# A change to a kernel

A Trainium2 kernel in raw Bass. Each change is traced through the code before it is run; then its result is given, and at the end why.

## The inputs

From the reference program:

~~~python
D_MODEL = 1024
BATCH = 1
SEQ = 256
DEPTH = 2
GRID_W = 64
N_HEADS = 16
HEAD_DIM = D_MODEL // N_HEADS
MAX_WIN_ROWS = 8
WIN_COLS = 16
COL_QBLOCK = 16
COL_BAND = COL_QBLOCK + WIN_COLS
NEG_INF = -1e30
CONV_WIDTH = 3
PEER_HEADS = 8
PEER_N_KEYS = 128
PEER_N_EXPERTS = PEER_N_KEYS * PEER_N_KEYS
PEER_TOPK = 16
PEER_KEY_DIM = 256
PEER_HALF_DIM = PEER_KEY_DIM // 2
PEER_TOK_CHUNK = 128
N_MIXERS = 2
RMS_EPS = 1e-6
HEAD_DIM_2 = 64
ROPE_THETA = 10000.0
NORM_EPS = 1e-6
Q_BLOCK = 128
NEG_INF_2 = -1e30
FORCE_SELECT = 1e9
NSA_HEADS = 8
NSA_KV_GROUPS = 2
NSA_HEADS_PER_GROUP = NSA_HEADS // NSA_KV_GROUPS
NSA_CMP_LEN = 32
NSA_CMP_STRIDE = 16
NSA_SEL_LEN = 64
NSA_SEL_TOPK = 16
NSA_WINDOW = 512
NSA_BRANCHES = 3
MOBA_HEADS = 8
MOBA_BLOCK = 256
MOBA_TOPK = 3
MEM_LEN = 256
MEM_HEADS = 4
RET_HEADS = 4
RET_QK_DIM = D_MODEL // RET_HEADS
RET_V_DIM = 2 * D_MODEL // RET_HEADS
RET_CHUNK = 128
NSA_Q_W = NSA_HEADS * HEAD_DIM_2
NSA_KV_W = NSA_KV_GROUPS * HEAD_DIM_2
def setup_inputs(seed=0):
    out = dict(first_inputs(seed))
    for name, value in second_inputs(seed + 1).items():
        if name != "x":
            out[name + "_2"] = value
    return out
def setup_inputs(seed=0):
    import zlib
    import numpy as np
    out = dict(_drawn_inputs(seed))
    spreads = {}
    factors = {'norm_ffn': 4.047,
     'l0_norm_g_2': 8.0,
     'l0_nsa_gate_b_2': 8.0,
     'l0_cmp_pe_k_2': 8.0,
     'l0_cmp_pe_v_2': 3.538,
     'l1_norm_g_2': 2.773,
     'l1_w_mem_kv_2': 3.07,
     'mem_norm_g_2': 8.0,
     'final_norm_g_2': 2.791}
    for name, (base, spread) in spreads.items():
        noise = np.random.default_rng([zlib.crc32(name.encode()), seed]).standard_normal(out[name].shape)
        drawn = base * np.exp(spread * noise) if base else spread * noise
        out[name] = jnp.asarray(drawn.astype(out[name].dtype))
    for name, factor in factors.items():
        out[name] = (out[name] * factor).astype(out[name].dtype)
    return out
~~~

## The kernel

This version passes the check below. Parts that the changes do not touch are left out, as marked.

~~~python
import math
from contextlib import ExitStack
import numpy as np
import concourse.bass as bass
from concourse import mybir
F32 = mybir.dt.float32
F32R = mybir.dt.float32r
BF16 = mybir.dt.bfloat16
U32 = mybir.dt.uint32
I32 = mybir.dt.int32
ALU = mybir.AluOpType
ACT = mybir.ActivationFunctionType
AX = mybir.AxisListType.X
P = 128
SEQ, D = 256, 1024
TT = SEQ // P
KT = D // P
# ... lines 18 to 22 left out
NA_HEADS, HEAD = 16, 64
PEER_HEADS, N_KEYS, TOPK = 8, 128, 16
# ... lines 25 to 46 left out
NORMS = ("attn", "peer0", "conv", "peer1", "mem", "even", "odd")
# ... lines 48 to 52 left out
E_PROJ, E_T, E_ROPED = 0, 8752, 13872
# ... lines 54 to 59 left out
O_DECAY = 22016
O_YT = O_ROPED
UNIT = 1024
UKT = 2
RAW, SPLIT = 4, 2
HALF = N_KEYS // 2
# ... lines 66 to 73 stand in the diff
        self.at = {}
        self.bank, self.turn, self.own = [], [], []
        self.filled, self.told = [0] * 8, [0] * 8
        self.next = {ring: 0 for ring in self.RINGS}
    def add(self, name, count=1, own=True, ring="all"):
        for _ in range(count):
            b = self.RINGS[ring][self.next[ring] % len(self.RINGS[ring])]
            self.next[ring] += 1
            self.at.setdefault(name, []).append(len(self.bank))
            self.bank.append(b)
            self.turn.append(self.filled[b])
            self.filled[b] += 1
            self.told[b] += own
            self.own.append(self.told[b] if own else None)
    def of(self, name, k=0):
        return self.at[name][k]
# ... lines 90 to 128 left out
def build(nc, d, out):
    ctx = ExitStack()
    with ctx:
# ... lines 132 to 147 left out
        resid = place("resid", [P, TT, D])
# ... lines 149 to 173 left out
        mem_in_T = parts("mem_in", E_T, KT)
        ev_out = parts("ev_out", E_YT, EVEN_OUT // P)
        od_out = parts("od_out", O_YT, ODD_OUT // P)
        x_in = [xh, xl]
# ... lines 178 to 182 left out
        second = place("second", [P, 2, N_KEYS, GROUP], BF16, at)
        at += 2 * 2 * N_KEYS * GROUP
# ... lines 185 to 191 left out
        def view(off, *shape):
            n = math.prod(shape)
            names = "abcd"[:len(shape)]
            v = arena[:, off:off + n]
            if len(shape) == 1:
                return v
            return v.rearrange(f"p ({' '.join(names)}) -> p {' '.join(names)}",
                               **{c: s for c, s in zip(names[1:], shape[1:])})
        def aux_view(off, *shape):
            n = math.prod(shape)
            names = "abcd"[:len(shape)]
            v = aux[:, off:off + n]
            if len(shape) == 1:
                return v
            return v.rearrange(f"p ({' '.join(names)}) -> p {' '.join(names)}",
                               **{c: s for c, s in zip(names[1:], shape[1:])})
        J = Jobs()
        units = []
        first_unit, chunk_end = {}, {}
        def weight(name, w, cols, order=None):
            first_unit[name], chunk_end[name] = len(units), []
# ... lines 213 to 218 left out
        def experts(layer):
            first_unit[f"up{layer}"] = len(units)
            units.extend([None] * N_KEYS)
            first_unit[f"down{layer}"] = len(units)
            units.extend([None] * N_KEYS)
        weight("qkv", d["attn_w_qkv"], 3 * D)
        weight("wo", d["attn_w_o"], D)
        weight("query0", d["peer_w_query"][0], 2048)
        experts(0)
        weight("conv_in", d["conv_w_in"], 3 * D, CONV_CHUNKS)
        weight("conv_out", d["conv_w_out"], D)
        weight("query1", d["peer_w_query"][1], 2048)
        experts(1)
        weight("mem0", d["l0_w_mem_kv_2"], 512)
        weight("mem1", d["l1_w_mem_kv_2"], 512)
        weight("even_in", d["l0_w_in_2"], EVEN_W)
        weight("even_out", d["l0_w_out_2"], D)
        weight("odd_in", d["l1_w_in_2"], ODD_W, ODD_CHUNKS)
        weight("odd_out", d["l1_w_out_2"], D)
        NA = attention_order(NA_HEADS)
        SEC = [("nsa_s", NSA_HEADS), ("nsa_w", NSA_HEADS), ("moba", MOBA_HEADS), ("mem_e", MEM_HEADS)]
        J.add("norm_attn", 4); J.add("qkv", 12, own=False); J.add("na", len(NA)); J.add("na_oT", 4); J.add("wo", 4, own=False)
# ... lines 241 to 247 stand in the diff
                if c < chunks:
                    J.add(name, 2, own=False, ring="projection")
                for u in range(KT // UKT):
                    for kind, k in plan.get((c, u), ()):
                        if kind in ("ev", "om"):
                            J.add(kind, len(head_step({"ev": EV, "om": OM}[kind], k)), ring="other")
                        elif kind == "ret_O":
                            J.add(kind, TT, ring="other")
                        elif kind in ("even_T", "hid", "kvc", "cmp_S", "cmp_T", "cmp_O", "odd_T", "ret_S"):
                            J.add(kind, ring="other")
        J.add("norm_even", 4)
        add_jobs("even_in", len(chunk_end["even_in"]), EVEN_PLAN)
        J.add("even_yT", 5); J.add("even_out", 4, own=False)
        J.add("norm_odd", 4)
        add_jobs("odd_in", len(ODD_CHUNKS), ODD_PLAN)
        J.add("odd_yT", 9); J.add("odd_out", 4, own=False)
        unit_of = {}
        for name, ends in chunk_end.items():
            for k, end in enumerate(ends):
                unit_of[J.of(name, 2 * k)] = unit_of[J.of(name, 2 * k + 1)] = end
# ... lines 268 to 271 left out
        def wait_filled(eng, j):
            if j in unit_of:
                eng.wait_ge(units_used, unit_of[j])
            else:
                eng.wait_ge(filled[J.bank[j]], J.own[j])
# ... lines 277 to 288 left out
        units_used = sem("units_used")
        x_whole, x_high, x_low = sem("x_whole"), sem("x_high"), sem("x_low")
        extra_loaded = {n: sem(f"{n}_loaded") for n in ("bias", "keys", "cmpw", "decay", "gain", "mem", "masks", "lanes")}
        residual_ready = sem("residual_ready")
        RES = {n: i + 1 for i, n in enumerate(("wo", "peer0", "conv", "peer1", "between", "even", "odd"))}
# ... lines 294 to 303 left out
        products, weighted = sem("router_products"), sem("experts_weighted")
        gelu_done = sem("gelu_done")
        g_high, g_low = sem("gated_high"), sem("gated_low")
# ... lines 307 to 320 left out
        def split_groups():
            order, n = {}, 0
            for name, count_ in (("norm_attn", 4), ("na_oT", 4), ("norm_peer0", 4), ("norm_conv", 4), ("conv", 4),
                                 ("norm_peer1", 4), ("norm_mem", 4), ("norm_even", 4), ("even_yT", 5),
# ... lines 325 to 328 left out
        XG = split_groups()
        s_buf = aux_view(0, 3, TT, SEQ)
        pT_buf = aux_view(1536, 2, 2, TT, P)
        gain_bc = aux_view(2560, D)
        causal = aux_view(3584, TT, SEQ)
        cmp_mask = aux_view(4096, 2, TT, 16)
# ... lines 335 to 341 stand in the diff
        EQ, EMQ, EMK, EEQ, EKC, EVC, EKS, EKW = 0, 4, 8, 12, 14, 15, 16, 18
        ev_proj = view(E_PROJ, TT, EVEN_W)
        od_proj = view(O_PROJ, TT, ODD_W)
        mem_kT = view(M_K, 2, 2, SEQ)
        mem_v = view(M_V, 2, TT, 256)
        oT = view(O_T, 18, SEQ)
# ... lines 348 to 369 left out
        na_v, na_o = view(L_V, TT, D), view(L_O, TT, D)
# ... lines 371 to 399 left out
        o_q, o_k = view(O_ROPED, TT, D), view(O_ROPED + 2048, TT, D)
# ... lines 401 to 420 left out
        NORM_ORDER = ("attn", "peer0", "conv", "peer1", "mem", "even", "odd")
        block = ctx.enter_context(nc.Block())
        @block.sync
        def _(sp):
            for t in range(TT):
                sp.dma_start(resid[:, t, :], d["x"][t * P:(t + 1) * P, :]).then_inc(x_loaded, 16)
            def load(n):
# ... lines 428 to 430 left out
                dst = raw[:, n % RAW, 0:kts * cols].rearrange("p (k n) -> p k n", k=kts)
                sp.dma_start(dst, src).then_inc(landed[n % RAW], 16)
            n = 0
            while n < len(units):
# ... lines 435 to 438 left out
                layer = 0 if n == first_unit["up0"] else 1
                for name in ("w_upT", "w_down"):
                    with sp.Fori(0, N_KEYS // RAW) as i:
                        for k in range(RAW):
                            sp.wait_ge(lo_ready, unit_wait(n + k - RAW + 1, i))
                            src = d[name][bass.ds(i * RAW + (layer * N_KEYS + k), 1)]
                            sp.dma_start(raw[:, (n + k) % RAW, :], src.rearrange("a p n -> p (a n)"))\
                                .then_inc(landed[(n + k) % RAW], 16)
                    n += N_KEYS
            sp.wait_ge(final_ready, 1)
            for t in range(TT):
                sp.dma_start(out[t * P:(t + 1) * P, :], resid[:, t, :]).then_inc(stored_out, 16)
            sp.wait_ge(stored_out, 16 * TT)
        @block.gpsimd
        def _(pool):
            def const(dst, src):
                pool.dma_start(dst, src).then_inc(const_loaded, 16)
            pool.dma_start(ident[:], d["c_ident"]).then_inc(norm_loaded, 16)
            pool.dma_start(gains[:], d["gains"]).then_inc(norm_loaded, 16)
            def row_scales():
                n = count("norm_p")
                pool.wait_ge(squared, 4 * n)
                pool.tensor_tensor(small[:, 4:6], small[:, 0:4:2], small[:, 1:4:2], ALU.add).then_inc(summed, 1)
                pool.wait_ge(summed, 2 * n - 1)
                pool.tensor_scalar(small[:, 4:6], small[:, 4:6], D * EPS, None, ALU.add).then_inc(summed, 1)
                pool.wait_ge(summed, 2 * n)
                pool.tensor_tensor(small[:, 6:8], small[:, 4:6], small[:, 58:60], ALU.pow).then_inc(row_scale, 1)
            pool.memset(small[:, 58:60], -0.5).then_inc(exponent, 1)
            pool.wait_ge(exponent, 1)
            row_scales()
            pool.dma_start(na_bias, d["na_bias"]).then_inc(extra_loaded["bias"], 16)
            const(iota[:], d["c_iota"].partition_broadcast(P))
            const(convw[:], d["conv_w"])
            const(pos_i[:], d["positions"])
            const(gate_b[:], d["gate_b"].partition_broadcast(P))
# ... lines 474 to 480 left out
            def dump(name):
                if DEBUG:
                    pool.wait_ge(residual_ready, 4 * RES[name])
                    pool.dma_start(d["dbg"][RES[name] - 1], resid[:]).then_inc(sem("dbg"), 16)
            for layer, done in enumerate(("wo", "conv")):
                row_scales()
                pool.dma_start(view(P_KEYS, HP, N_KEYS), d["keysT"][layer])\
                    .then_inc(extra_loaded["keys"], 16)
# ... lines 489 to 502 stand in the diff
            for kv in "kv":
                for g in range(NSA_GROUPS):
                    pool.dma_start(w1[kv][g * HEAD:(g + 1) * HEAD], d[f"w1_{kv}"])\
                        .then_inc(extra_loaded["cmpw"], 16)
            dump("between")
            row_scales()
            pool.dma_start(decay, d["c_decay"]).then_inc(extra_loaded["decay"], 16)
            pool.dma_start(gain_bc, d["final_norm"].partition_broadcast(P)).then_inc(extra_loaded["gain"], 16)
            dump("even")
            for n in range(TT * RET_HEADS):
                pool.wait_ge(ret_var, n + 1)
                pool.tensor_scalar(small[:, 4:5], ret_stats[:, n, 1:2], EPS, None, ALU.add).then_inc(ret_shifted, 1)
# ... lines 515 to 517 left out
            row_scales()
            dump("odd")
        @block.tensor
        def _(pe):
# ... lines 522 to 532 left out
            def split_ready(name, n):
                pe.wait_ge(x_low, XG[name] + n)
            def norm(name, src=resid):
                for g in range(4):
                    j = take(f"norm_{name}", g)
                    t, k0 = g % 2, (g // 2) * 4
                    if g < 2:
                        pe.wait_ge(scale_ready, 2 * NORM_ORDER.index(name) + t + 1)
                    for k in range(4):
                        last = pe.matmul(bank(j)[:, k * P:(k + 1) * P], lhsT=src[:, t, (k0 + k) * P:(k0 + k + 1) * P],
                                         rhs=scale[:, t, :], start=True, stop=True)
                    done(last, j)
            def norm_parts(name):
                return lambda k0: split_ready(f"norm_{name}", 2 if k0 < 4 else 4)
            def project(name, forms, lhs, tiles=KT, k=0, after=lambda u: None, ready=None):
                for form in forms:
                    js = [take(name, k), take(name, k + 1)]
                    k += 2
                    for k0 in range(0, tiles, UKT):
# ... lines 552 to 580 left out
                        last.then_inc(units_used, 1)
# ... lines 582 to 590 left out
            def attention(name, order, heads, base, some=None):
                for k in range(len(order)) if some is None else some:
# ... lines 593 to 606 left out
                    else:
                        wait_read(pe, J.of(name, order.index(("T", a))))
# ... lines 609 to 614 left out
            def peer(layer):
# ... lines 616 to 618 left out
                pe.wait_ge(extra_loaded["keys"], 16 * (layer + 1))
# ... lines 620 to 628 left out
                u0, d0 = first_unit[f"up{layer}"], first_unit[f"down{layer}"]
# ... lines 630 to 632 left out
                def up(t, i=0):
                    n, b = u0 + t, t % 2
                    w = [x[:, n % SPLIT, :].rearrange("p (k e) -> p k e", k=KT) for x in (wh, wl)]
                    if t >= 2 or not isinstance(i, int):
                        pe.wait_ge(gelu_done, unit_wait(N_KEYS * layer + t - 1, i))
# ... lines 638 to 643 left out
                    last.then_inc(units_used, 1)
                def down(t, i=0, start=False, stop=False):
                    n = d0 + t
                    g = [x[:, t % SPLIT, :] for x in (gh, gl)]
                    for part in range(2):
                        pe.wait_ge((hi_ready, lo_ready)[part], unit_wait(n + 1, i))
                        w = (wh, wl)[part][:, n % SPLIT, :]
                        for gp in range(2 - part):
                            if part == 0:
                                pe.wait_ge((g_high, g_low)[gp], unit_wait(N_KEYS * layer + t + 1, i))
                            for m in range(TT):
                                for h in range(2):
                                    last = pe.matmul(banks[4 + 2 * m + h][:, :], lhsT=g[gp][:, m * P:(m + 1) * P],
                                                     rhs=w[:, h * 512:(h + 1) * 512],
                                                     start=start and part == 0 and gp == 0, stop=stop and part == 1)
                    last.then_inc(units_used, 1)
                def router(half, q, i=0):
                    s, c0 = q // 2 % 2, q % 2 * 4
                    pe.wait_ge(onehots, i * 2 + (g0 + 32 * half + q // 2 + 1))
                    if half or q >= 2 or not isinstance(i, int):
                        pe.wait_ge(weighted, unit_wait(q0 + 64 * half + q - 1, i))
# ... lines 665 to 672 left out
                with pe.Fori(0, (HALF - 4) // 4) as i:
# ... lines 674 to 677 left out
                for t in range(TT):
                    j = take(f"idxT{layer}", t)
                    if t == 0:
                        pe.wait_ge(gelu_done, N_KEYS * layer + HALF + LEAD - 2)
# ... lines 682 to 692 left out
                with pe.Fori(1, (HALF - LEAD) // 4) as i:
# ... lines 694 to 696 left out
                for q in range(HALF - LEAD, HALF):
                    router(0, q)
                for k in range(4):
                    down(k, start=(k == 0))
                    router(1, k)
                with pe.Fori(1, HALF // 4) as i:
# ... lines 703 to 709 stand in the diff
                    down(t, stop=(t == N_KEYS - 1))
                unit[0] += 2 * N_KEYS
            def even_steps(c, u):
                for kind, k in EVEN_PLAN.get((c, u), ()):
                    if kind == "even_T":
                        g = EVEN_T_TILES[k]
                        if EVEN_ROPED[k]:
                            pe.wait_ge(roped, EVEN_ROPED[k])
                        for chunk in {7: (1,), 6: (7, 8)}.get(g, ()):
                            for t in range(TT):
                                wait_read(pe, J.of("even_in", 2 * chunk + t))
# ... lines 721 to 724 left out
                    elif kind == "hid":
                        j, r = take("hid", k), k * HEAD
                        if k == 0:
                            pe.wait_ge(extra_loaded["cmpw"], 64)
# ... lines 729 to 772 left out
                    elif kind == "ev":
                        for g in {0: (0, 1, 3), 8: (4,), 16: (5, 6, 7, 8), 24: (9,)}.get(k, ()):
                            wait_read(pe, J.of("even_T", g))
                        if k == 16 + LAG["O"]:
                            for j in (12, 13):
                                wait_read(pe, J.of("even_in", j))
# ... lines 779 to 815 left out
            norm("attn")
            project("qkv", "TTTTNN", x_in, ready=norm_parts("attn"))
# ... lines 818 to 822 left out
            for a in range(NA_HEADS):
                wait_read(pe, J.of("na", NA.index(("O", a))))
            transposes("na_oT", [[na_o[:, t, i * P:(i + 1) * P] for i in (2 * g, 2 * g + 1) for t in range(TT)]
                                 for g in range(4)], lambda k: None)
            project("wo", "NN", na_out, ready=lambda k0: split_ready("na_oT", k0 // 2 + 1))
            norm("peer0")
            peer(0)
            norm("conv")
            project("conv_in", "TTTTTT", x_in, ready=norm_parts("conv"))
# ... lines 832 to 838 stand in the diff
            for c in range(len(EVEN_CHUNKS) + 1):
                if c < len(EVEN_CHUNKS):
                    project("even_in", "N", x_in, k=2 * c, after=lambda u: even_steps(c, u), ready=norm_parts("even"))
                else:
                    even_steps(c, 0)
            pe.wait_ge(y_ready, 1)
# ... lines 845 to 847 left out
            norm("odd")
            for c in range(len(ODD_CHUNKS)):
                project("odd_in", "N", x_in, k=2 * c, after=lambda u: odd_steps(c, u), ready=norm_parts("odd"))
# ... lines 851 to 856 left out
        def _(act):
# ... lines 858 to 860 left out
            def evac(dst, j, src=None, func=ACT.Copy, scale=1.0):
                wait_filled(act, j)
                act.activation(dst, bank(j)[:, :] if src is None else src, func, scale=scale).then_inc(read[J.bank[j]], 1)
                wait_read(act, j)
            issued = [0]
            def high(n, i=0):
                kts, cols = (1, UNIT) if units[n] is None else units[n][1:]
                act.wait_ge(landed[n % RAW], i * 16 + 16 * (n // RAW + 1))
                if n >= SPLIT:
                    act.wait_ge(units_used, unit_wait(n - SPLIT + 1, i))
                act.activation(wh[:, n % SPLIT, 0:kts * cols], raw[:, n % RAW, 0:kts * cols], ACT.Copy)\
                    .then_inc(hi_ready, 1)
            def highs(end, ahead=SPLIT):
                while issued[0] < min(end + ahead, len(units)):
                    high(issued[0])
                    issued[0] += 1
            def split_x(name, dst, tiles_of=2, count_=4, whole=None):
                for g in range(count_):
                    n = XG[name] + g
                    if whole is None:
                        j = J.of(name, g)
                        wait_filled(act, j)
                        act.activation(dst[0][:, 2 * g:2 * g + 2, :].rearrange("p a b -> p (a b)"), bank(j)[:, :],
# ... lines 884 to 887 left out
            def norm_split(name, dst=x_in):
                t0 = NORM_ORDER.index(name) * 4
                def whole(g):
                    t, k0 = g % 2, (g // 2) * 4
                    return (t0 + g + 1, dst[0][:, k0:k0 + 4, t * P:(t + 1) * P],
                            x_tmp[:, g].rearrange("p (k q) -> p k q", k=4))
                split_x(f"norm_{name}", dst, whole=whole)
            def norm(src, ready, then=None):
                for p in range(4):
                    ready(p + 1)
                    c, t = p // 2, p % 2
                    act.activation(squares[:, p], src[:, t, c * 512:(c + 1) * 512], ACT.Square,
                                   accum_out=small[:, 2 * t + c:2 * t + c + 1]).then_inc(squared, 1)
                if then:
                    highs(first_unit[then])
            def attention(name, order, heads, base, some=None):
                for kind, a in order if some is None else [order[k] for k in some]:
# ... lines 905 to 915 left out
                    elif kind == "T":
                        evac(pT_buf[:, n % 2].rearrange("p a b c -> p (a b c)"), J.of(name, order.index(("T", a))))
            def peer(layer):
                norm_split(f"peer{layer}")
                qT = view(P_QT, HP, SEQ)
                for k in range(8):
                    highs(unit_of[J.of(f"query{layer}", k)])
                    evac(qT[:, 2 * k:2 * k + 2, :].rearrange("p a b -> p (a b)"), J.of(f"query{layer}", k))
                sc = view(P_SC, TT, HP, N_KEYS)
# ... lines 925 to 927 left out
                u0, d0 = first_unit[f"up{layer}"], first_unit[f"down{layer}"]
                assert issued[0] == u0 + SPLIT
                def gelu(t, i=0):
                    act.wait_ge(units_used, unit_wait(u0 + t + 1, i))
                    dst = acts[:, bass.ds(i * 4 + t, 1), :].rearrange("p a b -> p (a b)")
                    act.activation(dst, banks[t % 2][:, 0:SEQ], ACT.Gelu).then_inc(gelu_done, 1)
                def tiles(t0, t1):
                    with act.Fori(0, (t1 - t0) // 4) as i:
                        for k in range(4):
                            gelu(t0 + k, i)
                            high(u0 + t0 + k + SPLIT, i)
# ... lines 939 to 943 left out
                tiles(HALF + LEAD - 4, N_KEYS)
                def gated_high(t, i=0):
                    if t >= SPLIT or not isinstance(i, int):
                        act.wait_ge(units_used, unit_wait(d0 + t - SPLIT + 1, i))
                    src = acts[:, bass.ds(i * 4 + t, 1), :].rearrange("p a b -> p (a b)")
                    act.activation(gh[:, t % SPLIT, :], src, ACT.Copy).then_inc(g_high, 1)
                act.wait_ge(weighted, 128 * layer + 64)
                for t in range(SPLIT):
                    gated_high(t)
                with act.Fori(0, HALF // 4 - 1) as i:
                    for k in range(2, 6):
                        high(d0 + k, i)
                        gated_high(k, i)
                for t in range(HALF - 2, HALF):
# ... lines 958 to 971 stand in the diff
                        g = EVEN_T_TILES[k]
                        evac(eT[:, 2 * g:2 * g + 2, :].rearrange("p a b -> p (a b)"), J.of("even_T", k))
                    elif kind == "hid":
                        r, j = k * HEAD, J.of("hid", k)
                        evac(hid_sb[r:r + HEAD, :, 0:N_CMP], j,
                             bank(j)[r:r + HEAD, 0:32].rearrange("p (a n) -> p a n", a=2)[:, :, 0:N_CMP], ACT.Silu)
# ... lines 978 to 1003 left out
            def updated(name):
                return lambda p: act.wait_ge(residual_ready, 4 * (RES[name] - 1) + p)
            norm(resid, lambda p: act.wait_ge(x_loaded, 16 * TT), "qkv")
            norm_split("attn")
            for k in range(4):
                highs(unit_of[J.of("qkv", k)])
                evac(na_q[:, 2 * k:2 * k + 2, :].rearrange("p a b -> p (a b)"), J.of("qkv", k), scale=HEAD ** -0.5)
            for k in range(8, 12):
                c, t = (k - 8) // 2, k % 2
                highs(unit_of[J.of("qkv", k)])
# ... lines 1014 to 1016 left out
            highs(unit_of[J.of("wo", 3)], 0)
            norm(resid, updated("wo"), "query0")
            peer(0)
            norm(resid, updated("peer0"), "conv_in")
            norm_split("conv")
            cT = view(C_C, KT, SEQ)
            for h in range(2):
                for k in range(2):
                    j, i = J.of("conv_in", 6 * h + k), 4 * h + 2 * k
                    highs(unit_of[j])
                    evac(cT[:, i:i + 2, :].rearrange("p a b -> p (a b)"), j)
                highs(unit_of[J.of("conv_in", 6 * h + 4)])
                for g in range(2 * h, 2 * h + 2):
                    act.wait_ge(conv_ready, g + 1)
                    act.activation(conv_out[0][:, 2 * g:2 * g + 2], view(C_Y, KT, SEQ)[:, 2 * g:2 * g + 2], ACT.Copy)\
                        .then_inc(x_high, 1)
            highs(unit_of[J.of("conv_out", 3)], 0)
# ... lines 1034 to 1050 stand in the diff
            act.wait_ge(tables, 1)
            for c in range(len(EVEN_CHUNKS) + 1):
                for u in range(KT // UKT):
                    if c < len(EVEN_CHUNKS):
                        highs(first_unit["even_in"] + KT // UKT * c + u + 1)
                        if u == KT // UKT - 1:
                            n = min(CHUNK, EVEN_W - c * CHUNK)
                            for t in range(TT):
                                j = J.of("even_in", 2 * c + t)
# ... lines 1060 to 1062 left out
            highs(unit_of[J.of("even_out", 3)], 0)
            norm(resid, updated("even"), "odd_in")
            norm_split("odd")
            for c, cols in enumerate(ODD_CHUNKS):
                for u in range(KT // UKT):
                    highs(first_unit["odd_in"] + KT // UKT * c + u + 1)
# ... lines 1069 to 1073 left out
            highs(unit_of[J.of("odd_out", 3)])
            norm(resid, updated("odd"))
        @block.vector
        def _(dve):
# ... lines 1078 to 1088 left out
            def low(n, i=0):
                kts, cols = (1, UNIT) if units[n] is None else units[n][1:]
                dve.wait_ge(hi_ready, unit_wait(n + 1, i))
                tt(wl[:, n % SPLIT, 0:kts * cols], raw[:, n % RAW, 0:kts * cols],
                   wh[:, n % SPLIT, 0:kts * cols].bitcast(F32), ALU.subtract).then_inc(lo_ready, 1)
            def lows(end, ahead=SPLIT):
                while issued[0] < min(end + ahead, len(units)):
                    low(issued[0])
                    issued[0] += 1
            def split_low(name, dst, count_):
                for g in range(count_):
                    n, j = XG[name] + g, J.of(name, g)
                    dve.wait_ge(x_high, n + 1)
                    hi = dst[0][:, 2 * g:2 * g + 2, :].rearrange("p a b -> p (a b)")
                    lo = dst[1][:, 2 * g:2 * g + 2, :].rearrange("p a b -> p (a b)")
                    tell(tt(lo, bank(j)[:, :], hi.bitcast(F32), ALU.subtract), x_low, n + 1)
# ... lines 1105 to 1116 stand in the diff
                    wait_filled(dve, j)
                    gain = gains[:, i, k0:k0 + 4].unsqueeze(2).to_broadcast([P, 4, P])
                    tell(tt(x_tmp[:, g].rearrange("p (k q) -> p k q", k=4),
                            bank(j)[:, :].rearrange("p (k q) -> p k q", k=4), gain, ALU.mult), x_whole, w0 + g + 1)
                    read_out(dve.nop(), j)
                def lower(g):
                    t, k0 = g % 2, (g // 2) * 4
                    dve.wait_ge(x_high, x0 + g + 1)
                    tell(tt(dst[1][:, k0:k0 + 4, t * P:(t + 1) * P], x_tmp[:, g].rearrange("p (k q) -> p k q", k=4),
                            dst[0][:, k0:k0 + 4, t * P:(t + 1) * P].bitcast(F32), ALU.subtract), x_low, x0 + g + 1)
                whole(0)
                whole(1)
# ... lines 1129 to 1139 stand in the diff
                dve.wait_ge(extra_loaded["gain"], 16 * n)
                for c in range(2):
                    for t in range(TT):
                        r = resid[:, t, c * CHUNK:(c + 1) * CHUNK]
                        updated(stt(r, r, small[:, 6 + t:7 + t], gain_bc[:, c * CHUNK:(c + 1) * CHUNK], ALU.mult, ALU.mult))
            def updated(ins):
                tell(ins, residual_ready, count("residual"))
            def add_out(name):
                for k in range(4):
                    c, t = k // 2, k % 2
                    j = J.of(name, k)
                    lows(unit_of[j], SPLIT if c == 0 else 0)
                    wait_filled(dve, j)
                    r = resid[:, t, c * CHUNK:(c + 1) * CHUNK]
                    updated(tt(r, bank(j)[:, :], r, ALU.add))
                    read_out(dve.nop(), j)
            def attention(name, order, heads, base, mask, scale, finish, some=None):
                for kind, a in order if some is None else [order[k] for k in some]:
                    n = base + a
                    if kind == "S":
                        j = J.of(name, order.index(("S", a)))
# ... lines 1161 to 1164 left out
                        if m is None:
                            read_out(ts(s, src, scale, None, ALU.mult), j)
                        else:
                            read_out(stt(s, src, scale, m, ALU.mult, ALU.add), j)
                        tell(dve.tensor_reduce(small[:, 8 + (n % 4) * 2:10 + (n % 4) * 2], s, AX, ALU.max, negate=True),
                             scores_shifted, n + 1)
                    elif kind == "O":
                        j = J.of(name, order.index(("O", a)))
# ... lines 1173 to 1177 left out
            def peer(layer):
                u0, d0 = first_unit[f"up{layer}"], first_unit[f"down{layer}"]
                lows(u0)
                sc = view(P_SC, TT, HP, N_KEYS)
                ops, tile = [0], [SPLIT]
                def between():
                    ops[0] += 1
                    if ops[0] % 4 == 0 and tile[0] < HALF + LEAD - 4:
                        low(u0 + tile[0])
# ... lines 1187 to 1196 left out
                rest = scratch(N_KEYS)
# ... lines 1198 to 1273 left out
                dve.wait_ge(extra_loaded["lanes"], 16 * (layer + 1))
# ... lines 1275 to 1291 left out
                def weigh(half, q, i=0):
                    dve.wait_ge(products, unit_wait(q0 + 64 * half + q + 1, i))
                    a = acts[:, half * HALF:(half + 1) * HALF, bass.ds(i * 16 + q * 4, 4)]
                    tt(a, banks[2 + q % 2][:, 0:4 * HALF].rearrange("p (c i) -> p i c", c=4), a, ALU.mult)\
                        .then_inc(weighted, 1)
                def gated_low(t, i=0):
                    dve.wait_ge(g_high, unit_wait(N_KEYS * layer + t + 1, i))
                    src = acts[:, bass.ds(i * 4 + t, 1), :].rearrange("p a b -> p (a b)")
                    tt(gl[:, t % SPLIT, :], src, gh[:, t % SPLIT, :].bitcast(F32), ALU.subtract).then_inc(g_low, 1)
                dve.wait_ge(gelu_done, N_KEYS * layer + HALF)
                low(u0 + HALF + LEAD - 2)
                build_keys(0, 0)
                low(u0 + HALF + LEAD - 1)
                build_weights(0, 0)
                low(u0 + HALF + LEAD)
# ... lines 1307 to 1317 left out
                def low_up(k, i):
                    low(u0 + HALF + LEAD + 1 + k, i)
                def low_down(k, i):
                    low(d0 + 1 + k, i)
                    gated_low(1 + k, i)
                for k in range(4):
                    weigh_and_build(0, k, 0, low_up)
                with dve.Fori(1, (HALF - LEAD) // 4) as i:
# ... lines 1326 to 1333 left out
                dve.wait_ge(gelu_done, N_KEYS * (layer + 1))
                gated_low(0)
# ... lines 1336 to 1341 left out
                    weigh_and_build(1, k, 0, lambda k, i: low_down(k + 1, i))
                with dve.Fori(1, HALF // 4 - 1) as i:
                    for k in range(4):
                        weigh_and_build(1, k, i, lambda k, i: low_down(k + 1, i))
                build_weights(1, HALF // 2 - 1)
                for k in range(HALF - 4, HALF):
# ... lines 1348 to 1358 stand in the diff
                        r = resid[:, t, c * CHUNK:(c + 1) * CHUNK]
                        updated(tt(r, banks[4 + 2 * t + c][:, :], r, ALU.add))
            dve.wait_ge(norm_loaded, 16 * 2)
            norm("attn", "qkv")
            dve.wait_ge(const_loaded, 16 * N_CONST)
            for k in range(4, 8):
                j = J.of("qkv", k)
                lows(unit_of[j])
# ... lines 1367 to 1369 left out
            lows(unit_of[J.of("qkv", 11)])
            dve.wait_ge(extra_loaded["bias"], 16)
# ... lines 1372 to 1379 left out
            norm("peer0", "query0")
# ... lines 1381 to 1384 left out
            norm("conv", "conv_in")
            cT, y = view(C_C, KT, SEQ), view(C_Y, KT, SEQ)
            for h in range(2):
                for k in range(2):
                    j, i = J.of("conv_in", 6 * h + 2 + k), 4 * h + 2 * k
                    lows(unit_of[j])
# ... lines 1391 to 1394 left out
                for i in range(4):
                    k = 4 * h + i
                    step(ts(y[:, k], u[:, k, 0:SEQ], convw[:, k, 0:1], None, ALU.mult))
                    for tap in (1, 2):
                        step(stt(y[:, k], u[:, k, tap:tap + SEQ], convw[:, k, tap:tap + 1], y[:, k], ALU.mult, ALU.add))
                    lows(first_unit["conv_in"] + KT // UKT * (3 * h + 2) + i + 1)
# ... lines 1401 to 1405 left out
                    read_out(dve.nop(), j)
                for g in range(2 * h, 2 * h + 2):
                    n = XG["conv"] + g + 1
                    dve.wait_ge(x_high, n)
                    tell(tt(conv_out[1][:, 2 * g:2 * g + 2], y[:, 2 * g:2 * g + 2],
                            conv_out[0][:, 2 * g:2 * g + 2].bitcast(F32), ALU.subtract), x_low, n)
# ... lines 1412 to 1421 stand in the diff
            two_pi = 2 * math.pi
            c1 = float(np.float32(6.28125))
            c2 = float(np.float32(two_pi - c1))
            c3 = float(two_pi - c1 - c2)
            turns = view(E_TMP, TT, ROPES)
            for t in range(TT):
                step(ts(sinT[:, t], inv_freq[:], pos_f[:, t:t + 1], None, ALU.mult))
            step(ts(turns, sinT, 1.0 / two_pi, 12582912.0, ALU.mult, ALU.add))
            step(ts(turns, turns, 12582912.0, None, ALU.subtract))
            for c in (c1, c2, c3):
                step(stt(sinT, turns, -c, sinT, ALU.mult, ALU.add))
# ... lines 1433 to 1435 left out
            step(ts(cosT, cosT, -1.0, math.pi / 2, ALU.mult, ALU.add))
            tell(dve.nop(), angle_ready, 1)
            dve.wait_ge(tables, 1)
            def rope(dst, src, heads, hd, f0, dups=1):
# ... lines 1440 to 1448 left out
                for o in dst_v:
                    step(tt(o[:, :, 0], a[:, :, 0], b[:, :, 1], ALU.subtract))
                    step(tt(o[:, :, 1], a[:, :, 1], b[:, :, 0], ALU.add))
            def as_heads(v, hd):
                return v.rearrange("p (h s f) -> p h s f", s=2, f=hd // 2)
            def chunks_read(name, a, b, chunks):
                for c in range(a // CHUNK, (b - 1) // CHUNK + 1):
                    for t in range(TT):
                        wait_read(dve, J.of(name, 2 * chunks.index(c) + t))
# ... lines 1458 to 1460 left out
            def even_steps(c, u):
                for kind, k in EVEN_PLAN.get((c, u), ()):
                    if kind == "rope":
                        name, t = EVEN_ROPES[k]
                        w = 512 if name in ("nq", "mq", "mk") else 128
                        chunks_read("even_in", EVEN[name], EVEN[name] + w, EVEN_CHUNKS)
# ... lines 1467 to 1543 left out
            def ev_finish(a, j, r):
# ... lines 1545 to 1550 left out
                for t in range(TT):
                    o = bank(j)[:, t * HEAD:(t + 1) * HEAD]
                    if name in ("nsa_s", "nsa_w"):
                        dst = nsa_o[:, t, h * HEAD:(h + 1) * HEAD]
                        ins = stt(dst, o, r[:, t:t + 1], dst, ALU.mult, ALU.add)
                    else:
                        z = EVEN["mz" if name == "moba" else "ez"] + h * HEAD
                        dst = ev_proj[:, t, z:z + HEAD]
# ... lines 1559 to 1571 left out
            def om_finish(a, j, r):
                if a == 0:
                    dve.wait_ge(silu_done, 4)
                for t in range(TT):
                    z = ODD["ez"] + a * HEAD
                    dst = od_proj[:, t, z:z + HEAD]
                    ins = stt(dst, bank(j)[:, t * HEAD:(t + 1) * HEAD], r[:, t:t + 1], dst, ALU.mult, ALU.mult)
                read_out(ins, j)
            def odd_steps(c, u):
                for kind, k in ODD_PLAN.get((c, u), ()):
                    if kind == "rope":
# ... lines 1583 to 1585 left out
                        dst = (o_q, o_k)[k // 4][:, t, hh * 512:(hh + 1) * 512]
                        rope(None, (t, [as_heads(dst, RET_QK)], od_proj[:, t, a:a + 512]), 2, RET_QK, ROPE)
                        tell(dve.nop(), roped, len(EVEN_ROPES) + k + 1)
                    elif kind == "ret_S":
                        j = J.of("ret_S", k)
                        wait_filled(dve, j)
                        if k == 0:
                            dve.wait_ge(extra_loaded["decay"], 16)
# ... lines 1594 to 1690 left out
        d["dbg"] = nc.dram_tensor("dbg", (7, P, TT, D), F32, kind="ExternalOutput").ap()
# ... lines 1692 to 1694 left out
~~~

## The check

Each version is built for the chip and then run in the instruction-level simulator with its race detector on. The run must end, and the outputs must be finite and agree with the reference within bounds. A version can fail by a data race, a semaphore race, a deadlock, NaN or inf, wrong values, a read of memory that it has not written, or a refusal by the build. The simulator fills memory that was never written with NaN and refuses most reads of bytes that still belong to an earlier tile.

## Change 1, to the kernel above

~~~diff
--- before.py
+++ after.py
@@ -66,8 +66,9 @@
 GROUP = 8
 WIDE, NARROW = 4, 4
 CANDS = WIDE * TOPK + (TOPK - WIDE) * NARROW
+MEM_SQUARES, MEM_SPLIT = HALF + 16, HALF + 34
 LEAD = 8
-DEBUG = False
+DEBUG = True
 class Jobs:
     RINGS = {"all": range(8), "projection": range(4), "other": range(4, 8)}
     def __init__(self):
@@ -241,7 +242,7 @@
         J.add("norm_peer0", 4); J.add("query0", 8, own=False); J.add("scores0", 8); J.add("idxT0", 2)
         J.add("norm_conv", 4); J.add("conv_in", 12, own=False); J.add("conv_out", 4, own=False)
         J.add("norm_peer1", 4); J.add("query1", 8, own=False); J.add("scores1", 8); J.add("idxT1", 2)
-        J.add("norm_mem", 4); J.add("mem0", 2, own=False); J.add("mem1", 2, own=False)
+        J.add("norm_mem", 4, ring="projection"); J.add("mem0", 2, own=False); J.add("mem1", 2, own=False)
         EV, OM = attention_order(sum(n for _, n in SEC)), attention_order(MEM_HEADS)
         def add_jobs(name, chunks, plan):
             for c in range(chunks + 1):
@@ -335,7 +336,7 @@
         inv_freq = aux_view(4160, ROPES)
         cmp_small = aux_view(4320, 320)
         squares = aux_view(0, 4, 512)
-        scale = aux_view(4640, TT, P)
+        scale = aux_view(2048, TT, P)
         x_tmp = aux_view(0, 4, 4 * P)
         acts = view(0, N_KEYS, SEQ)
         eT = view(E_T, 20, SEQ)
@@ -489,14 +490,17 @@
                 pool.wait_ge(x_low, XG[f"norm_peer{layer}"] + 4)
                 pool.dma_start(lanes[:], d["c_lanes"].partition_broadcast(P)).then_inc(extra_loaded["lanes"], 16)
                 dump(done)
+                if layer == 1:
+                    pool.wait_ge(units_used, first_unit["down1"] + HALF)
+                    for t in range(TT):
+                        pool.dma_start(view(0, TT, D)[:, t, :], d["mem"][t * P:(t + 1) * P, :])\
+                            .then_inc(extra_loaded["mem"], 16)
+                    pool.wait_ge(weighted, 128 * (layer + 1))
+                    pool.dma_start(gain_bc, d["norm_final"].partition_broadcast(P)).then_inc(extra_loaded["gain"], 16)
+                    row_scales()
                 row_scales()
                 dump(("peer0", "peer1")[layer])
-            for t in range(TT):
-                pool.dma_start(view(0, TT, D)[:, t, :], d["mem"][t * P:(t + 1) * P, :])\
-                    .then_inc(extra_loaded["mem"], 16)
-            pool.dma_start(gain_bc, d["norm_final"].partition_broadcast(P)).then_inc(extra_loaded["gain"], 16)
             pool.dma_start(inv_freq, d["c_inv_freq"].partition_broadcast(P)).then_inc(extra_loaded["masks"], 16)
-            row_scales()
             pool.dma_start(causal, d["c_causal"]).then_inc(extra_loaded["masks"], 16)
             pool.dma_start(cmp_mask, d["c_cmp_mask"]).then_inc(extra_loaded["masks"], 16)
             row_scales()
@@ -703,7 +707,12 @@
                     for k in range(4):
                         down(k, i)
                         router(1, k, i)
-                with pe.Fori(HALF // 4, N_KEYS // 4 - 1) as i:
+                if layer == 1:
+                    with pe.Fori(HALF // 4, 3 * HALF // 8) as i:
+                        for k in range(4):
+                            down(k, i)
+                    norm("mem", view(0, TT, D))
+                with pe.Fori((3 * HALF // 8) if layer else HALF // 4, N_KEYS // 4 - 1) as i:
                     for k in range(4):
                         down(k, i)
                 for t in range(N_KEYS - 4, N_KEYS):
@@ -832,7 +841,6 @@
             project("conv_out", "NN", conv_out, ready=lambda k0: split_ready("conv", k0 // 2 + 1))
             norm("peer1")
             peer(1)
-            norm("mem", view(0, TT, D))
             project("mem0", "M", mem_in_T, ready=norm_parts("mem"))
             project("mem1", "M", mem_in_T)
             norm("even")
@@ -958,14 +966,25 @@
                     high(d0 + t)
                     gated_high(t)
                 act.wait_ge(weighted, 128 * layer + 128)
-                with act.Fori(0, HALF // 4 - 1) as i:
-                    for k in range(HALF, HALF + 4):
-                        high(d0 + k, i)
-                        gated_high(k, i)
-                for t in range(N_KEYS - 4, N_KEYS):
-                    high(d0 + t)
-                    gated_high(t)
+                def gated_tiles(t0, t1):
+                    with act.Fori(0, (t1 - t0) // 4) as i:
+                        for k in range(t0, t0 + 4):
+                            high(d0 + k, i)
+                            gated_high(k, i)
+                    for t in range(t1 - (t1 - t0) % 4, t1):
+                        high(d0 + t)
+                        gated_high(t)
+                if layer == 0:
+                    gated_tiles(HALF, N_KEYS)
+                else:
+                    gated_tiles(HALF, MEM_SQUARES)
+                    norm(view(0, TT, D), lambda p: act.wait_ge(extra_loaded["mem"], 16 * TT))
+                    gated_tiles(MEM_SQUARES, MEM_SPLIT)
+                    norm_split("mem", mem_in_T)
+                    gated_tiles(MEM_SPLIT, N_KEYS)
                 issued[0] = d0 + N_KEYS
+                if layer == 1:
+                    highs(first_unit["mem0"])
             def even_steps(c, u):
                 for kind, k in EVEN_PLAN.get((c, u), ()):
                     if kind == "even_T" and k != 2:
@@ -1034,17 +1053,13 @@
             norm(resid, updated("conv"), "query1")
             peer(1)
             norm(resid, updated("peer1"))
-            mem_rows = view(0, TT, D)
-            def mem_in(p):
-                act.wait_ge(residual_ready, 4 * RES["between"])
-                act.wait_ge(extra_loaded["mem"], 16 * TT)
-            norm(mem_rows, mem_in, "mem0")
-            norm_split("mem", mem_in_T)
+            highs(first_unit["mem1"], 0)
+            norm(resid, updated("between"))
             for l in range(2):
-                highs(unit_of[J.of(f"mem{l}", 0)])
+                highs(unit_of[J.of(f"mem{l}", 0)], 0)
                 evac(mem_kT[:, l].rearrange("p a b -> p (a b)"), J.of(f"mem{l}", 0))
                 evac(mem_v[:, l].rearrange("p a b -> p (a b)"), J.of(f"mem{l}", 1))
-            norm(resid, updated("between"), "even_in")
+            highs(first_unit["even_in"])
             norm_split("even")
             act.wait_ge(angle_ready, 1)
             act.activation(view(ROPE_AT, 2 * TT * ROPES), view(ROPE_AT, 2 * TT * ROPES), ACT.Sin).then_inc(tables, 1)
@@ -1105,12 +1120,13 @@
                     read_out(dve.nop(), j)
             def row_scales():
                 dve.wait_ge(row_scale, count("norm_v"))
-            def norm(name, then, dst=x_in):
+            def norm_scale(name):
                 row_scales()
-                i, w0, x0 = NORMS.index(name), 4 * NORM_ORDER.index(name), XG[f"norm_{name}"]
                 for t in range(TT):
                     tell(ts(scale[:, t, :], ident[:], small[:, 6 + t:7 + t], math.sqrt(D), ALU.mult, ALU.mult),
                          scale_ready, 2 * NORM_ORDER.index(name) + t + 1)
+            def norm_parts(name, then=None, dst=x_in):
+                i, w0, x0 = NORMS.index(name), 4 * NORM_ORDER.index(name), XG[f"norm_{name}"]
                 def whole(g):
                     j = J.of(f"norm_{name}", g)
                     k0 = (g // 2) * 4
@@ -1129,11 +1145,16 @@
                 lower(0)
                 whole(2)
                 lower(1)
-                lows(first_unit[then], 1)
+                if then:
+                    lows(first_unit[then], 1)
                 whole(3)
                 lower(2)
                 lower(3)
-                lows(first_unit[then], 2)
+                if then:
+                    lows(first_unit[then], 2)
+            def norm(name, then):
+                norm_scale(name)
+                norm_parts(name, then)
             def norm_rows(n):
                 row_scales()
                 step(ts(small[:, 6:8], small[:, 6:8], math.sqrt(D), None, ALU.mult))
@@ -1348,11 +1369,25 @@
                     if k < HALF - 2:
                         low_down(k + 1, 0)
                     weigh(1, k)
-                with dve.Fori(0, HALF // 4) as i:
-                    for k in range(HALF, HALF + 4):
-                        low(d0 + k, i)
-                        gated_low(k, i)
+                def gated_tiles(t0, t1):
+                    with dve.Fori(0, (t1 - t0) // 4) as i:
+                        for k in range(t0, t0 + 4):
+                            low(d0 + k, i)
+                            gated_low(k, i)
+                    for t in range(t1 - (t1 - t0) % 4, t1):
+                        low(d0 + t)
+                        gated_low(t)
+                if layer == 0:
+                    gated_tiles(HALF, N_KEYS)
+                else:
+                    gated_tiles(HALF, MEM_SQUARES)
+                    norm_scale("mem")
+                    gated_tiles(MEM_SQUARES, MEM_SPLIT)
+                    norm_parts("mem", dst=mem_in_T)
+                    gated_tiles(MEM_SPLIT, N_KEYS)
                 issued[0] = d0 + N_KEYS
+                if layer == 1:
+                    lows(first_unit["mem0"])
                 dve.wait_ge(units_used, d0 + N_KEYS)
                 for c in range(2):
                     for t in range(TT):
@@ -1412,10 +1447,12 @@
             add_out("conv_out")
             norm("peer1", "query1")
             peer(1)
+            lows(first_unit["mem0"] + 3, 0)
             norm_rows(1)
-            norm("mem", "mem0", mem_in_T)
-            lows(unit_of[J.of("mem1", 0)])
-            norm("even", "even_in")
+            lows(first_unit["mem1"], 0)
+            norm_scale("even")
+            lows(unit_of[J.of("mem1", 0)], 0)
+            norm_parts("even", "even_in")
             pos_f = small[:, 56:58]
             step(dve.tensor_copy(pos_f, pos_i[:]))
             dve.wait_ge(extra_loaded["masks"], 16 * 3)
~~~

### Trace

1. Inventory, in diff order.
 - Constants: `MEM_SQUARES` = 80 and `MEM_SPLIT` = 98 are added, and `DEBUG` becomes True.
 - Jobs: `norm_mem` moves to ring "projection", banks 0 to 3.
 - `scale` moves from aux 4640 to aux 2048.
 - Pool: the mem loads, the gain load and a `row_scales` move into layer 1, behind `units_used` and `weighted`. Flipping `DEBUG` also activates the unchanged `dump`.
 - PE: `norm("mem")` moves into the down loop of layer 1, after tile 95.
 - ACT: `gated_tiles` splits the down loop, with the mem norm and split inside it. Later norms are reordered.
 - DVE: `norm` splits into `norm_scale` and `norm_parts`, placed at tiles 80 and 98. Later lows are reordered.

2. Does moving `scale` collide? It occupies 2*128 = 256 words, 2048 to 2303. `x_tmp` and `squares` end at 2048 and `gain_bc` starts at 2560, so neither overlaps. `pT_buf` spans 1536 to 2559 and does overlap. `norm_peer0` writes `scale` after `row_scale`, which follows `squared`. ACT's squares there wait for `updated("wo")`, and the wo product follows every PE use of `pT_buf`. That direction closes. For later attention, most writer lines are left out.

3. Do the mem rows overwrite live acts? `view(0, TT, D)` is words 0 to 2047, which is acts tiles 0 to 7. Pool first runs `pool.wait_ge(units_used, first_unit["down1"] + HALF)`, so downs 0 to 63 have completed. Those downs waited for `g_high` and `g_low`, so ACT and DVE have read tiles 0 to 7. Half 1 of `weigh` writes only tiles 64 and up. Closed.

4. Does `mem_in_T` overwrite live acts? It starts at word 8752, in tile 34. With two parts of 8*256 words it would end at 12848, in tile 50. ACT writes it after `gated_tiles(80, 98)`, well past its own reads. It also waits for `x_whole`, which DVE tells only after its `gated_low` through tile 97. Closed.

5. Loop arithmetic in `gated_tiles`.
 - (64, 80): 4 trips, no tail.
 - (80, 98): 4 trips cover 80 to 95, and the tail is 96 and 97.
 - (98, 128): 7 trips cover 98 to 125, and the tail is 126 and 127.
 - A step of four units raises `landed` by 16 per trip whatever n % 4 is, matching `i * 16`. No tile is skipped or repeated.

6. Can the three engines deadlock around `norm("mem")`? PE's `Fori(16, 24)` covers downs 64 to 95, and the norm follows. Down 95 needs `high` and `gated_high` for 95. ACT passes its squares at tile 80 once the mem rows land, and those need only downs to 63. ACT then runs to tile 97, whose wait is `units_used` >= d0 + 96, met by down 95 ahead of PE's norm. DVE's `norm_scale` needs Pool's `row_scale`, which needs `squared`, issued by ACT before tile 80. DVE then goes on to 97 and to `whole(0)`, which waits for PE's norm. PE resumes at down 96, already prepared. No cycle.

7. Can banks 0 to 3 collide? Up tiles use banks 0 and 1, router tiles use 2 and 3, and down uses 4 to 7. Before down 64, ACT has waited `weighted >= 128 * layer + 128`, so the router banks have been read. The last `gelu` on ACT precedes its gated tiles. Down 95 therefore orders PE's norm writes after both. Closed.

8. Do the `row_scales` counts still pair? ACT's order is peer1, mem, final norm, even. Pool runs one `row_scales` at the head of layer 1, then the mem one, then the loop's own, then the one after the masks. DVE runs peer1, `norm_scale("mem")`, `norm_rows(1)`, `norm_scale("even")`. All agree. The gain load waits for `weighted` 256, and DVE's wait on `extra_loaded["gain"]` keeps its count.

9. `DEBUG = True` activates:
 `pool.wait_ge(residual_ready, 4 * RES[name])`
 `pool.dma_start(d["dbg"][RES[name] - 1], resid[:]).then_inc(sem("dbg"), 16)`.
 For "wo" the wait is for 4, so the DMA reads all of `resid` after DVE's four `add_out("wo")` writes. Read-after-write is ordered. Does anything hold the next write of `resid` until this DMA has read it?

10. The next writer is DVE at the end of `peer(0)`: `updated(tt(r, banks[4 + 2 * t + c][:, :], r, ALU.add))` with r a slice of `resid`. Its printed waits include `units_used`, `g_high`, `products`, `gelu_done` and the layer's `extra_loaded["lanes"]`. The lanes DMA is issued before `dump(done)`, and so is the keys DMA, so neither count says anything about the dump. `sem("dbg")` is incremented by the dump, but no printed line waits on it.

11. Could Pool's own order cover it? After `dump("wo")` Pool runs the conv `row_scales`, whose `squared` wait follows ACT's squares of the peer0 residual. That comes after the conflicting write. The Trainium skill's DMA page makes the completion semaphore a kernel author's means of ordering DMAs, and queue position does not replace it. Hence the DMA read of 128 x 2048 words and DVE's in-place add are unordered on every schedule, even if in practice the DMA ends long before.

12. Do the other dumps repeat it? `dump("peer0")` waits for 8 while `add_out("conv_out")` writes `resid` next. `dump("peer1")` waits for 16 while `norm_rows(1)` rewrites `resid` in place. Neither write has a wait on the dump. The helper `sem` and the guard around the `d["dbg"]` declaration are partly left out; a refusal over repeated semaphore names cannot be read from the printed lines.

13. Weighing: the moved mem norm closes on data, banks, counts and progress. The active dumps leave DMA reads of `resid` that no later writer waits for, first between `dump("wo")` and the peer 0 update, and that holds on every schedule. The values themselves would probably be right, so the forecast is a report from the race detector, with a build refusal as the lesser possibility.

Verdict before the run: it fails with a data race (chance of passing: 8 in 100).

### Result

The version failed with a data race.

~~~text
RaceCondition: Single-core race (core 0)
WRITE(resid_49) without proper synchronization with prior op READ(resid_49) that updates dbg to 16, but this WRITE only waited on dbg >= 0. The prior op is SDMA packets on SWDGE queue 0 (qPoolDynamic) engines 0,1,2,3,4,5,6,7,8,9,10,11,12,13,14,15 (#17 on engine 0).
Prior Instruction I-759 :  PL DMACopy wait:S[residual_ready]>=4 out=[dt.float32@dbg_set:[[2048, 128], [1, 2048]]] in=[dt.float32@resid_49_set:[[2048, 128], [1, 2048]]] queue=qPoolDynamic mode=Copy oob_is_err=True cce_op=AluOpType.bypass single_packet=False ant_dge_precooked=False  update:S[dbg]+=16
Current Instruction I-13651 : DVE TensorTensor wait:S[units_used]>=304 out=[dt.float32@resid_49_set:[[2048, 128], [1, 512]]] in=[dt.float32@bank4_set:[[512, 128], [1, 512]], dt.float32@resid_49_set:[[2048, 128], [1, 512]]] op=AluOpType.add  update:S[residual_ready]++1
~~~

## Trying a fix

Steps 9 to 11 found it. I-759 is the `dump("wo")` DMA: it waits for `residual_ready` >= 4 and adds 16 to `dbg`. I-13651 is the layer 0 `updated(tt(...))`, after `units_used` >= 304. The line at fault is `DEBUG = True`, unrelated to the moved norm; restoring it also stops the dumps of step 12.

~~~diff
--- before.py
+++ after.py
@@ -69,5 +69,5 @@
 MEM_SQUARES, MEM_SPLIT = HALF + 16, HALF + 34
 LEAD = 8
-DEBUG = True
+DEBUG = False
 class Jobs:
     RINGS = {"all": range(8), "projection": range(4), "other": range(4, 8)}
~~~

With `DEBUG` False, `dump` issues no DMA, so no read of `resid` is left unordered before the next add, and the mem norm stays inside the layer 1 loop. No count depends on `dbg`. The risk is a fault that the first report hid: the dumps also held Pool back through `residual_ready`. The mem and gain loads keep their own waits on `units_used` and `weighted`, so that risk looks small, though left-out lines use the same scratch memory. Chance of passing: 88 in 100.

The patched version passed the check.

The run confirms that, with `DEBUG` False, the moved mem norm, its waits and its loop splits pass together; the patched version was not run on a chip. The dump's read of `resid` is no longer emitted, so the fault is cured by removing the access, not by ordering it. The patch gives up the debug snapshots. To keep them, the first write of `resid` after each dump would have to be ordered after that DMA's completion, by a wait on DVE or by a chain of waits through another engine.

## Why change 1 failed

The deciding rule agrees with the Trainium skill's DMA page: once the full completion increment has arrived, the transfer is done. DVE's add has neither a wait on that increment nor any other chain that starts after the dump's read.

The starting kernel holds the same `dump` lines; `DEBUG = False` kept them from being emitted.

On a chip the two accesses are equally unordered. A late read would spoil a `dbg` snapshot, not `out`; the whole of `peer(0)` lies between them, so actual harm is unlikely but not excluded (not run).

The trace in hindsight. Steps 9 to 11 decided it: they name the message's pair, `dump("wo")` against the peer 0 update, and the missing wait on `dbg`.

Step 12's doubt about a build refusal is settled: the program was built and ran to the detector. Its later dumps were not reached; the patched version emits none of them. The patched version's pass also supports the conclusions of steps 2 to 8 for the simulator. Step 2's later attention writers and step 4's `parts` layout rested on left-out lines.

To carry over. When a change turns on a flag that enables DMAs out of a live buffer, check that the buffer's next write is ordered after each such DMA's completion, by a direct wait or through another engine; the wait before the DMA orders only the earlier writes.
